# A change to a kernel

A Trainium2 kernel in raw Bass. Each change is traced through the code before it is run; then its result is given, and at the end why.

## The inputs

From the reference program:

~~~python
D_MODEL = 1024
BATCH = 1
SEQ = 512
DEPTH = 1
N_META = 16
GLA_H = 4
GLA_DK = D_MODEL // 2 // GLA_H
GLA_DV = D_MODEL // GLA_H
GLA_LR = 16
GLA_TAU = 16.0
GLA_CHUNK = 64
DSA_H = 16
DSA_DH = D_MODEL // DSA_H
DSA_Q_LORA = D_MODEL // 4
DSA_KV_LAT = D_MODEL // 8
IDX_H = 8
IDX_D = 64
TOPK_MAX = 256
QBLK = 128
ML_H = 4
ML_DK = D_MODEL // 2 // ML_H
ML_DV = D_MODEL // ML_H
ML_CONV = 4
ML_CHUNK = 64
T5_BUCKETS = 32
T5_MAX_DIST = 128
D_FF = 4 * D_MODEL
EPS = 1e-6
NEG = -1e30
COL_SPLITS = (
    GLA_H * GLA_DK, GLA_H * GLA_DK, GLA_H * GLA_DV, GLA_H * GLA_DV, GLA_LR,
    DSA_Q_LORA, DSA_KV_LAT, IDX_D, IDX_H,
    ML_H * ML_DK, ML_H * ML_DK, ML_H * ML_DV, ML_H * ML_DV, ML_H, ML_H,
    D_MODEL, D_MODEL, D_MODEL,
)
N_COLS = sum(COL_SPLITS)
kernel_name = "hybrid_gla_dsa_mlstm_trunk"
~~~

The reference program's inputs, by name, type and shape:

~~~text
x: float32 [1, 512, 1024]
meta_tokens: float32 [16, 1024]
t5_bias: float32 [32, 16]
g_pre_mix: float32 [1, 1024]
w_in: float32 [1, 1024, 9696]
b_in: float32 [1, 9696]
w_gla_a2: float32 [1, 16, 512]
b_gla_a: float32 [1, 512]
g_gla_head: float32 [1, 256]
w_br_gla: float32 [1, 1024, 1024]
g_dsa_q: float32 [1, 256]
w_dsa_uq: float32 [1, 256, 2048]
w_idx_q: float32 [1, 256, 512]
g_dsa_kv: float32 [1, 128]
w_dsa_uv: float32 [1, 16, 128, 64]
idx_ln_g: float32 [1, 64]
idx_ln_b: float32 [1, 64]
w_br_dsa: float32 [1, 1024, 1024]
ml_conv: float32 [1, 4, 1024]
ml_f_bias: float32 [1, 4]
g_ml_head: float32 [1, 256]
w_br_ml: float32 [1, 1024, 1024]
w_out: float32 [1, 1024, 1024]
g_post_mix: float32 [1, 1024]
g_pre_mlp: float32 [1, 1024]
w_up: float32 [1, 1024, 4096]
w_down: float32 [1, 4096, 1024]
g_post_mlp: float32 [1, 1024]
~~~

## The kernel

This version passes the check below. Parts that the changes do not touch are left out, as marked.

~~~python
import concourse.bass as bass
from concourse import mybir
from contextlib import ExitStack
FP32 = mybir.dt.float32
F32R = mybir.dt.float32r
BF16 = mybir.dt.bfloat16
U32 = mybir.dt.uint32
ACT = mybir.ActivationFunctionType
ALU = mybir.AluOpType
D = 1024
SEQ = 512
META = 16
ALL = META + SEQ
HALF = ALL // 2
P = 128
KT = D // P
QT = SEQ // P
HEADS = 4
DK = D // 2 // HEADS
DV = D // HEADS
DSA_H = 16
IDX_H = 8
TOPK = 128
FF = 4 * D
FT = FF // P
BUCKETS = 32
LINE = 655
LPITCH = 656
EPS = 1e-6
BIG = 1e30
MARK = -3e38
TILE_AT = [0, 112, 240, 368, 496]
TILE_ROWS = [112, 128, 128, 128, META]
TILE_KEYS = [128, 256, 384, 512, ALL]
BIAS_AT = [368, 256, 128, 0]
LEVELS = [64, 32, 16, 8, 4, 2, 1]
FROM = [0, P - META, 2 * P - META, 3 * P - META]
DIAG = [P - META, P, P, P + META]
NRAW = 3
NHL = 4
CH = 1024
PIECE = CH // 4
C_GQ, C_GK, C_GV, C_GR, C_GA = 0, 512, 1024, 2048, 3072
C_CQ, C_CKV, C_IK, C_IW = 3088, 3344, 3472, 3536
C_MQ, C_MK, C_MV, C_MO, C_MI, C_MF = 3544, 4056, 4568, 5592, 6616, 6620
C_GATE = 6624
ROWS = {}
ROW_LIST = []
def _rows():
    at = 0
    for name, n, src in [
        ("gq", 4, "b_in"), ("gk", 4, "b_in"), ("gv", 8, "b_in"), ("gr", 8, "b_in"), ("cq", 2, "b_in"), ("ckv", 1, "b_in"),
        ("ik", 1, "b_in"), ("mq", 4, "b_in"), ("mk", 4, "b_in"), ("mv", 8, "b_in"), ("mo", 8, "b_in"), ("gate", 24, "b_in"),
        ("a2", 4, "b_gla_a"), ("hg", 2, "g_gla_head"),
        ("hm", 2, "g_ml_head"), ("dq", 2, "g_dsa_q"), ("dkv", 1, "g_dsa_kv"), ("ig", 1, "idx_ln_g"),
        ("ib", 1, "idx_ln_b"), ("fb", 1, "ml_f_bias"), ("cv", 32, "ml_conv"),
    ]:
        ROWS[name] = at
        ROW_LIST.append((name, n, src))
        at += n
    return at
NROW = _rows()
COLUMNS = {"gq": C_GQ, "gk": C_GK, "gr": C_GR, "cq": C_CQ, "ckv": C_CKV, "mq": C_MQ, "mk": C_MK,
           "mo": C_MO, "gate": C_GATE}
WIDTHS = {"ig": 64, "ib": 64}
JOINED = {"gq": 24, "cq": 3, "mq": 24}
FOLLOWS = ("gk", "gv", "gr", "ckv", "mk", "mv", "mo")
def row_sources(a, name, count, src):
    if name == "ik":
        return [((0, at), a[src][0:1, c0:c0 + n]) for at, c0, n in JOINT]
    if name == "fb":
        return [((0, 64), a[src][0:1, 0:HEADS])]
    w = WIDTHS.get(name, P)
    if src == "ml_conv":
        return [((0, 0), a[src][0].rearrange("k (t p) -> (k t) p", p=P))]
    if name in FOLLOWS:
        return []
    c0 = COLUMNS.get(name, 0)
    count = JOINED.get(name, count)
    part = a[src][0, c0:c0 + count * w].rearrange("(t p) -> t p", p=w)
    if w == 64:
        return [((0, 0), part), ((0, 64), part)]
    return [((0, 0), part)]
NROWDMA = 20
JOINT = [(0, C_IK, 64), (64, C_MI, HEADS), (64 + HEADS, C_IW, 32 - HEADS), (96, C_MF, HEADS), (96 + HEADS, C_GA, 32 - HEADS)]
SCORE_FILL = {1: ["uq4"], 3: ["uq5"], 5: ["uq6"], 7: ["uq7"], 9: ["uq8", "mo0"], 11: ["uq9"], 13: ["uq10"], 15: ["uq11"],
              17: ["uq12", "mo1"], 19: ["uq13"], 21: ["uq14"], 23: ["uq15", "mo2"]}
TAIL_FILL = ["mo3"]
GROUP_FILL = ["gb2", "gb3", "gb4", "gb5", "gb6", "gb7", "mo4", "mo5", "mo6"]
LAST_FILL = "mo7"
RANKED_EARLY = 11
class Tile:
    def __init__(self, kind, m=P, kt=KT, both=False, rhs="x", off=0, width=P):
        self.kind, self.m, self.kt, self.both, self.rhs, self.off, self.width = kind, m, kt, both, rhs, off, width
def plan():
    chunks, tiles = [], {}
    state = {"done": 0, "slot": 0, "freed": [0, 0]}
    def tile(name, use, new=0, kind="F", **k):
        t = Tile(kind, **k)
        t.chunks = list(use)
        t.slot = state["slot"]
        state["slot"] ^= 1
        t.need = state["freed"][t.slot]
        state["freed"][t.slot] += 1
        t.freed = state["freed"][t.slot]
        state["done"] += 1
        t.val = state["done"]
        tiles[name] = t
        for c in t.chunks[:new]:
            chunks[c]["end"] = t.val
        return t
    def chunk(src, c0, ncol, kt=KT, k0=0):
        chunks.append(dict(src=src, c0=c0, n=ncol, kt=kt, k0=k0, end=None))
        return len(chunks) - 1
    def feature(name, src, c0, m=P, kt=KT, both=False, rhs="x"):
        c = chunk(src, c0, m, kt)
        tile(name, [c], 1, kind="F", m=m, kt=kt, both=both, rhs=rhs, off=0, width=m)
    def turned(name, v):
        tile(f"{name}T{v}", [], 0, kind="T")
    feature("cq0", "w_in", C_CQ)
    state["slot"] = 0
    feature("cq1", "w_in", C_CQ + P)
    tiles["cq1"].need = 0
    feature("ik", "w_in", None, both=True)
    feature("ckv", "w_in", C_CKV, both=True)
    for m in range(2):
        feature(f"gb{m}", "w_in", C_GATE + D + m * P)
    c = chunk("w_idx_q", 0, 512, 2)
    for m in range(4):
        tile(f"iq{m}", [c], int(m == 3), kind="F", m=P, kt=2, both=False, rhs="cq", off=m * P, width=512)
    latents = {}
    def query(h):
        if h // 4 not in latents:
            latents[h // 4] = chunk("w_dsa_uq", h // 4 * 512, 512, 2)
        tile(f"uq{h}", [latents[h // 4]], int(h % 4 == 3), kind="F", m=P, kt=2, both=False, rhs="cq", off=h % 4 * P, width=512)
    def gate(name):
        m = int(name[2:])
        feature(name, "w_in", (C_MO if name[:2] == "mo" else C_GATE + D) + m * P)
    for v in SCORE_FILL:
        for name in SCORE_FILL[v]:
            query(int(name[2:])) if name[:2] == "uq" else gate(name)
    for name in TAIL_FILL:
        gate(name)
    for h in range(4):
        query(h)
    for name in GROUP_FILL:
        gate(name)
    gate(LAST_FILL)
    for m in range(8):
        feature(f"yb{m}", "w_br_dsa", m * P, rhs="y")
    def gla(h):
        feature(f"gq{h}", "w_in", C_GQ + h * DK)
        if h == 1:
            turned("gv0", 0)
        feature(f"gk{h}", "w_in", C_GK + h * DK, both=True)
        if h == 1:
            turned("gv0", 1)
        tile(f"gg{h}", [], 0, kind="G")
    def pairs(name, c0, h):
        for v in range(2):
            feature(f"{name}{2 * h + v}", "w_in", c0 + (2 * h + v) * P)
    def gates(name, c0, m0, m1):
        for m in range(m0, m1):
            feature(f"{name}{m}", "w_in", c0 + m * P)
    def value(name, c0, h, v):
        feature(f"{name}{h}{v}", "w_in", c0 + (2 * h + v) * P, both=True)
    gla(0)
    value("gv", C_GV, 0, 0)
    value("gv", C_GV, 0, 1)
    for h in range(HEADS):
        if h + 1 < HEADS:
            gla(h + 1)
        else:
            gates("ta", C_GATE, 0, 2)
        pairs("gr", C_GR, h)
        if h + 1 < HEADS:
            value("gv", C_GV, h + 1, 0)
            value("gv", C_GV, h + 1, 1)
            turned(f"gv{h + 1}", 0)
            turned(f"gv{h + 1}", 1)
    gates("ta", C_GATE, 2, 8)
    for m in range(8):
        feature(f"ya{m}", "w_br_gla", m * P, rhs="y")
    feature("mq0", "w_in", C_MQ, both=True)
    feature("mk0", "w_in", C_MK, both=True)
    value("mv", C_MV, 0, 0)
    value("mv", C_MV, 0, 1)
    for h in range(HEADS):
        more = h + 1 < HEADS
        if more:
            feature(f"mq{h + 1}", "w_in", C_MQ + (h + 1) * DK, both=True)
        else:
            gates("tc", C_GATE + 2 * D, 0, 1)
        if h == 0:
            turned("mv0", 0)
        turned(f"mv{h}", 1)
        if more:
            feature(f"mk{h + 1}", "w_in", C_MK + (h + 1) * DK, both=True)
            value("mv", C_MV, h + 1, 0)
            turned(f"mv{h + 1}", 0)
            value("mv", C_MV, h + 1, 1)
        else:
            gates("tc", C_GATE + 2 * D, 1, 2)
    gates("tc", C_GATE + 2 * D, 2, 8)
    for m in range(8):
        feature(f"yc{m}", "w_br_ml", m * P, rhs="y")
    for hf in range(2):
        for n in range(4):
            c = chunk("w_out", hf * 512, 512, 2, 2 * n)
            tile(f"out{hf}_{n}", [c], 1, kind="O")
            state["slot"] ^= 1
            state["freed"][tiles[f"out{hf}_{n}"].slot] -= 1
    state["slot"] = 0
    for m in range(FT):
        feature(f"up{m}", "w_up", m * P, rhs="n")
    for hf in range(2):
        for n in range(FT // 2):
            c = chunk("w_down", hf * 512, 512, 2, 2 * n)
            tile(f"down{hf}_{n}", [c], 1, kind="O")
            state["slot"] ^= 1
            state["freed"][tiles[f"down{hf}_{n}"].slot] -= 1
    real, held = [], [None] * NHL
    for n, c in enumerate(chunks):
        if c is None:
            continue
        c["r"] = len(real)
        c["raw"] = c["r"] % NRAW
        c["hl"] = n % NHL
        c["after"] = held[c["hl"]]
        held[c["hl"]] = c["end"]
        real.append(c)
    total = [0] * NRAW
    for c in real:
        total[c["raw"]] += 16 * (len(JOINT) if c["c0"] is None else 1)
        c["load"] = total[c["raw"]]
    return chunks, real, tiles
def build(nc, a, line, scratch, rows, out):
    chunks, real, tl = plan()
    ctx = ExitStack()
    with ctx:
        def sb(name, shape, dt=FP32):
            return ctx.enter_context(nc.sbuf_tensor(name, shape, dt))
        def sem(name):
            return ctx.enter_context(nc.semaphore(name))
        def region(offset, specs):
            with ExitStack() as r:
                if offset:
                    r.enter_context(nc.sbuf_tensor(f"below_{specs[0][0]}", [P, offset // 4], FP32))
                return [r.enter_context(nc.sbuf_tensor(n, sh, dt)) for n, sh, dt in specs]
        wraw = sb("wraw", [P, NRAW, CH])
        whi = sb("whi", [P, NHL, CH], F32R)
        wlo = sb("wlo", [P, NHL, CH], F32R)
        ident = sb("ident", [P, P])
        identb = sb("identb", [P, P], BF16)
# ... lines 255 to 264 left out
        XO = 0
        MIXO = XO + 2 * KT * ALL * 4
        YO = MIXO + KT * SEQ * 4
        LO = YO + DSA_H * SEQ * 4
        PTO = LO + 4 * ALL * 4
        KVO = PTO + (2 * QT + 1) * 2 * P * 4
# ... lines 271 to 279 left out
        hold = nc.dram_tensor("hold", (KT, P, SEQ), FP32).ap()
        (table4,) = region(YO, [("table4", [P, 2, ALL], FP32)])
        QO = KVO + (ALL + QT * P + P) * 4 + QT * ALL * 2 + 3 * 72 * 4 + 2 * P * 4
        SO = QO + DSA_H * SEQ * 4
# ... lines 284 to 298 left out
        AO = YO + 2 * KT * SEQ * 4
# ... lines 300 to 304 left out
        BO = AO + (2 * SEQ * 2 + 2 * ALL + 2 * SEQ + 2 * ALL + 2 * QT * DV + 2 * DV + QT * SEQ + SEQ + 2 * SEQ + SEQ + 2 * SEQ + 2 * P) * 4
# ... lines 306 to 323 left out
        GR = slice(64, 64 + HEADS)
        um = um_[GR, :]
        u, lf, bcum, M, fbias = small[GR, :], lf_[GR, :], bcum_[GR, :], M_[GR, :], fbias_[GR, :]
        NO = XO + 2 * KT * SEQ * 4
        nh, nl = region(NO, [("nh", [P, KT, SEQ], F32R), ("nl", [P, KT, SEQ], F32R)])
        UO = NO + 2 * KT * SEQ * 4
# ... lines 330 to 335 left out
        def gate_store(m):
            return [vh[:, 0, 0:2, :].rearrange("p a b -> p (a b)"), vh[:, 0, 2:4, :].rearrange("p a b -> p (a b)"),
                    kh[:, 0, 0:SEQ], qh[:, 0, :], vT[:, 0, 0:SEQ], vT[:, 1, 0:SEQ], AT[:, 0, :], AT[:, 1, :]][m]
        def Ls(v):
            return L[:, v % 6, :] if v % 6 < 4 else rl[:, v % 6 - 4, :]
        GP = [ctx.enter_context(nc.psum_tensor(f"GP{i}", [P, 1024], FP32)) for i in range(2)]
        PA = [ctx.enter_context(nc.psum_tensor(f"PA{i}", [P, 1024], FP32)) for i in range(2)]
        def bank(i):
            return PA[i // 2][:, (i % 2) * SEQ:(i % 2 + 1) * SEQ]
        def halves(ps, n=P):
            return ps[0:n, :].rearrange("p (a b) -> p a b", a=2)[:, :, 0:HALF]
        def two(t, n=P):
            return t[0:n, 0:ALL].rearrange("p (a b) -> p a b", a=2)
        def accumulators(name, hf, t):
            pair = GP if hf else PA
            return pair[t // 2][:, (t % 2) * SEQ:(t % 2 + 1) * SEQ]
        def cc(name, k=0, n=P):
            return col[0:n, ROWS[name] + k:ROWS[name] + k + 1]
# ... lines 354 to 394 left out
        ROUNDS = TOPK // 8 + 1
        SCORES = (QT - 1) * IDX_H
        WIO = 768
        IWR = slice(64, 96)
        WTO = 704
        GROUPS = QT * NHEADS2 + 1
        TAIL = GROUPS - 1
        def pt_d_after(g):
            return max(g + 1 - 2 * NHEADS2, 0)
        NORM_A = 2 * NHEADS2
        def pt_a_after(g):
            return g + 1 + (g == TAIL)
        def pairs_of(t, g):
            return t.rearrange("p (s n) -> p s n", s=2)[:, :, 0:TILE_ROWS[g // NHEADS2]]
# ... lines 409 to 505 left out
        def _(act):
            n = [0]
            def seq(ins):
                n[0] += 1
                ins.then_inc(act_c, 1)
                act.wait_ge(act_c, n[0])
            def lnexp():
                nc.scalar.preload_act_table_set("natural_log_exp_and_others")
            def inv_root(t, src, width, wait=False, add=True):
                seq(nc.scalar.activation(t, src, ACT.Ln, bias=eps[0:t.shape[0], :] if add else 0.0, scale=1.0 / width))
                return nc.scalar.activation(t, t, ACT.Exp, scale=-0.5)
            def ready(name):
                t = tl[name]
                act.wait_ge(gemm_done, t.val)
                return GP[t.slot]
            def whole(name):
                act.wait_ge(gfree[tl[name].slot], tl[name].freed)
# ... lines 523 to 528 left out
            def input_norm(t):
                src = X[:, t, :] if t < QT else Xm[:, :]
                n_ = src.shape[0]
                act.wait_ge(ld_x[t], 16)
                seq(nc.scalar.activation(junk[0:n_, :], src, ACT.Square, accum_out=ss[0:n_, t:t + 1]))
                inv_root(ss[0:n_, t:t + 1], ss[0:n_, t:t + 1], D, wait=True).then_inc(rs_ok, 1)
            def input_high(t):
                if t == QT:
                    act.wait_ge(xt_ps, KT + 1)
                    nc.scalar.activation(xh[:, :, 0:META], PA[1][:, 0:KT * META].rearrange("p (k m) -> p k m", m=META),
                                         ACT.Copy).then_inc(xh_ok, 1)
                    return
                for hf in range(2):
                    act.wait_ge(xt_ps, 2 * t + hf + 1)
                    nc.scalar.activation(xh[:, 4 * hf:4 * hf + 4, META + t * P:META + (t + 1) * P],
                                         bank(2 * (t % 2) + hf).rearrange("p (f n) -> p f n", n=P), ACT.Copy).then_inc(xh_ok, 1)
# ... lines 545 to 553 left out
            def gate_b(m):
                nc.scalar.activation(mix[:, m, :], ready(f"gb{m}")[:, 0:SEQ], ACT.Identity, bias=cc("gate", 8 + m)).then_inc(gfree[tl[f"gb{m}"].slot], 1)
# ... lines 556 to 580 left out
            def index_query(m):
                nc.scalar.activation(qi[:, m, :], ready(f"iq{m}")[:, 0:SEQ], ACT.Copy, scale=0.125).then_inc(gfree[tl[f"iq{m}"].slot], 1)
# ... lines 583 to 589 left out
            def hold_in(m):
                if m:
                    act.wait_ge(hold_out, 16 * m)
                nc.scalar.activation(stage[:, :], ready(f"mo{m}")[:, 0:SEQ], ACT.Identity, bias=cc("mo", m)).then_inc(gfree[tl[f"mo{m}"].slot], 1)
            def hold_away(m):
                whole(f"mo{m}")
                act.dma_start(hold[m], stage[:, :]).then_inc(hold_out, 16)
            def query(h):
                nc.scalar.activation(qlat[:, h, :], ready(f"uq{h}")[:, 0:SEQ], ACT.Copy, scale=-float(P) ** -0.5).then_inc(gfree[tl[f"uq{h}"].slot], 1)
# ... lines 599 to 625 left out
            def exps(v):
                i = v // DSA_H
                r, w = TILE_ROWS[i] if i < QT else P, TILE_KEYS[i]
                act.wait_ge(lg_mn, v + 1)
                nc.scalar.activation(Ls(v)[0:r, 0:w], Ls(v)[0:r, 0:w], ACT.Exp, bias=low[0:r, v:v + 1], scale=-1.0,
                                     accum_out=psm[0:r, v:v + 1]).then_inc(p_exp, 1)
            def normalised(g):
                i = g // NHEADS2
                r, w = TILE_ROWS[i], TILE_KEYS[i]
                act.wait_ge(rc_ok, g + 1)
                for v in (2 * g, 2 * g + 1):
                    nc.scalar.activation(Ls(v)[0:r, 0:w], Ls(v)[0:r, 0:w], ACT.Copy, scale=prec[0:r, v:v + 1]).then_inc(p_nrm_a, 1)
# ... lines 638 to 690 left out
            def gate_of(h):
                ps = ready(f"gg{h}")
                if h:
                    act.wait_ge(gg_l, h)
                    act.wait_ge(G_ok, h)
                nc.scalar.activation(two(gch), halves(ps), ACT.Abs, bias=cc("a2", h)).then_inc(gg_a, 1)
                act.wait_ge(gg_a, h + 1)
                seq(nc.scalar.activation(gch[:, :], gch[:, :], ACT.Exp, scale=-1.0))
                nc.scalar.activation(gch[:, :], gch[:, :], ACT.Ln, bias=1.0).then_inc(gg_l, 1)
            def level(h, l):
                k = len(LEVELS) * h + l
                act.wait_ge(lv_w, k + 1)
                n_ = SEQ // 2 if LEVELS[l] == 1 else SEQ
                nc.scalar.activation(E[:, 0:n_], E[:, 0:n_], ACT.Exp, scale=1.0 / 16.0).then_inc(lv_e, 1)
# ... lines 705 to 715 left out
            def off_out(h):
                act.wait_ge(od_ps, 3 * h + 1)
                nc.scalar.activation(keysT, bank(0).rearrange("p (t n) -> p t n", t=QT), ACT.Copy).then_inc(od_ev, 1)
            def head_square(k, src):
                nc.scalar.activation(sqo[:, :, :], src, ACT.Square).then_inc(av_sq, 1)
            def head_norm(k):
                act.wait_ge(av_ss, k + 1)
                inv_root(rso[:, :], bank(2), DV).then_inc(av_rs, 1)
            def raw(h, v):
                m = 2 * h + v
                ps = ready(f"gr{m}")
                if h:
                    act.wait_ge(silu_ok, 2 * h)
                nc.scalar.activation(gtmp[:, v, :], ps[:, 0:SEQ], ACT.Identity, bias=cc("gr", m)).then_inc(gfree[tl[f"gr{m}"].slot], 1)
            def sigmoids(h):
                for v in range(2):
                    whole(f"gr{2 * h + v}")
                    if h:
                        act.wait_ge(y_ok, 2 * h)
                    nc.scalar.activation(sgate[:, v, :], gtmp[:, v, :], ACT.Sigmoid).then_inc(sg_ok, 1)
                lnexp()
            def gate_in(name, at, m):
                ps = ready(f"{name}{m}")
                nc.scalar.activation(gate_store(m), ps[:, 0:SEQ], ACT.Identity, bias=cc("gate", at + m)).then_inc(gfree[tl[f"{name}{m}"].slot], 1)
            def gates(name):
                for m in range(KT):
                    whole(f"{name}{m}")
                    nc.scalar.activation(gate_store(m), gate_store(m), ACT.Sigmoid).then_inc(gate_ok, 1)
                lnexp()
            def high_parts(base, h):
                for v in range(2):
                    m = 2 * h + v
                    act.wait_ge(y_ok, base + m + 1)
                    nc.scalar.activation(yh[:, m, :], on[:, v, :], ACT.Copy).then_inc(ms_ok, 1)
            def squared(h):
                act.wait_ge(av_ps, h + 1)
                head_square(h, PA[0][:, :].rearrange("p (a b) -> p a b", a=2))
            def value_in(name, h, v):
                if h:
                    act.wait_ge(gemm_done, tl[f"{name}{h - 1}T{v}"].val)
                t = tl[f"{name}{h}{v}"]
                nc.scalar.activation(two(vT[:, v, :]), halves(ready(f"{name}{h}{v}")), ACT.Identity,
                                     bias=cc(name, 2 * h + v)).then_inc(gfree[t.slot], 1)
            def values_copied(h):
                ps = ready(f"gv{h}T1")
                nc.scalar.activation(vh[:, h % 2, :, P:DV], ps[:, 0:SEQ].rearrange("p (t n) -> p t n", t=QT), ACT.Copy)
                nc.scalar.activation(vm[0:META, h % 2, P:DV], ps[0:META, SEQ:SEQ + P], ACT.Copy).then_inc(gfree[tl[f"gv{h}T1"].slot], 1)
# ... lines 763 to 765 left out
            for h in range(HEADS):
                last = h == HEADS - 1
                level(h, 0)
                if h:
# ... lines 770 to 772 left out
                if h:
                    head_norm(h - 1)
                if last:
                    gate_in("ta", 0, 0)
                level(h, 2)
                if h == 0:
                    values_copied(0)
                if last:
                    gate_in("ta", 0, 1)
                else:
# ... lines 783 to 791 left out
                off(h)
                if last:
                    gate_in("ta", 0, 2)
                off_out(h)
                if not last:
                    value_in("gv", h + 1, 0)
                sigmoids(h)
                if not last:
                    value_in("gv", h + 1, 1)
                if last:
                    gate_in("ta", 0, 3)
                    gate_in("ta", 0, 4)
# ... lines 804 to 820 left out
            def conv_in(h, q):
                k = 2 * h + q
                ps = ready(f"m{'qk'[q]}{h}")
                act.wait_ge(zpad, 1)
                if k:
                    act.wait_ge(cv_ok, k)
                nc.scalar.activation(zc[:, 3:3 + ALL].rearrange("p (a b) -> p a b", a=2), halves(ps), ACT.Identity,
                                     bias=cc(f"m{'qk'[q]}", h)).then_inc(gfree[tl[f"m{'qk'[q]}{h}"].slot], 1)
            def conv_sig(h, q):
                k = 2 * h + q
                act.wait_ge(cv_ok, k + 1)
                if k:
                    act.wait_ge(qk_ok, k)
                nc.scalar.activation(sgc[:, :], cv[:, :], ACT.Sigmoid).then_inc(cs_ok, 1)
            def fetch_maxima(h):
                if h:
                    act.wait_ge(md_ok, h)
                    act.wait_ge(w_ok, 8 * h)
                act.wait_ge(rows_out, 32)
                act.dma_start(Mb[:, :], rows[0, h:h + 1, META:ALL].broadcast_to([P, SEQ])).then_inc(mb_ok, 16)
            def maxima(h):
                if h:
                    act.wait_ge(dn_ok, h)
                act.dma_start(emn[:, :], rows[1, h:h + 1, META:ALL].broadcast_to([P, SEQ])).then_inc(em_in, 16)
                act.wait_ge(mb_ok, 16 * (h + 1))
                act.wait_ge(uT_ok, 2)
                if h:
                    act.wait_ge(at_ok, 5 * h)
                act.wait_ge(md_ok, h + 1)
                nc.scalar.activation(Wt[:, :], Mt[:, :], ACT.Exp, bias=uTt[:, h:h + 1], scale=-1.0).then_inc(w_ok, 1)
            def floor_of(h):
                act.wait_ge(em_in, 16 * (h + 1))
                nc.scalar.activation(emn[:, :], emn[:, :], ACT.Exp).then_inc(em_ok, 1)
            def decay(h, j):
                if j >= 2:
                    act.wait_ge(at_ok, 5 * h + j - 1)
                at, d = FROM[j], DIAG[j]
                nc.scalar.activation(Wd[:, j % 2, 0:d], Md[:, at:at + d], ACT.Exp, bias=uT[:, j, h:h + 1], scale=-1.0).then_inc(w_ok, 1)
                if j < QT - 1:
                    nc.scalar.activation(Wd[:, j % 2, d:SEQ - at], Mb[:, at + d:SEQ], ACT.Exp, bias=uT[:, j, h:h + 1],
                                         scale=-1.0).then_inc(w_ok, 1)
            def fetch_gates(h):
                act.wait_ge(y_ok, 8 + 2 * h)
                act.wait_ge(hold_out, 16 * KT)
                act.dma_start(sgate[:, :, :], hold[2 * h:2 * h + 2].rearrange("v p n -> p v n")).then_inc(ld_mo, 16)
            def out_gate(h, v):
                act.wait_ge(ld_mo, 16 * (h + 1))
                nc.scalar.activation(sgate[:, v, :], sgate[:, v, :], ACT.Sigmoid).then_inc(mo_sig, 1)
# ... lines 869 to 875 left out
            def head_squares(h):
                act.wait_ge(av_ps, HEADS + h + 1)
                nc.scalar.activation(sqo[:, :, :], PA[0][:, :].rearrange("p (a b) -> p a b", a=2), ACT.Square).then_inc(av_sq, 1)
                act.wait_ge(dn_ok, h + 1)
                nc.scalar.activation(gtmp[:, 1, :], gtmp[:, 0, :], ACT.Square, scale=(2 * EPS) ** 0.5).then_inc(dn_sq, 1)
            def head_root(h):
                act.wait_ge(av_ss, HEADS + h + 1)
                inv_root(rso[:, :], bank(2), DV, add=False).then_inc(av_rs, 1)
# ... lines 884 to 932 left out
            def first_half(k, t, src):
                seq(nc.scalar.activation(jk[:, :], src, ACT.Square, accum_out=ssf[:, k, t, 0:1]))
                return nc.scalar.activation(ssf[:, k, t, 0:1], ssf[:, k, t, 0:1], ACT.Identity, bias=eps[:, :], scale=1.0 / D)
            def root(k, t, src):
                seq(nc.scalar.activation(jk[:, :], src, ACT.Square, accum_out=ssf[:, k, t, 1:2]))
                seq(nc.scalar.activation(ssf[:, k, t, 0:1], ssf[:, k, t, 1:2], ACT.Ln, bias=ssf[:, k, t, 0:1], scale=1.0 / D))
                return nc.scalar.activation(ssf[:, k, t, 0:1], ssf[:, k, t, 0:1], ACT.Exp, scale=-0.5)
# ... lines 940 to 942 left out
            def projected(t):
                act.wait_ge(tok_done, t + 1)
                act.wait_ge(h0_ss, t + 1)
                root(0, t, accumulators("out", 1, t)).then_inc(o_ss, 1)
            def high_norm(t):
                for hf in range(2):
                    act.wait_ge(nt_ps, 2 * t + hf + 1)
                    nc.scalar.activation(nh[:, 4 * hf:4 * hf + 4, t * P:(t + 1) * P],
                                         accumulators("out", hf, t).rearrange("p (f n) -> p f n", n=P), ACT.Copy).then_inc(nh_ok, 1)
            def residual(t):
                act.wait_ge(h_ok, 2 * t + 1)
                seq(first_half(1, t, hres[:, t, 0:SEQ]))
                if t == QT - 1:
                    high_norm(t)
                act.wait_ge(h_ok, 2 * t + 2)
                seq(root(1, t, hres[:, t, SEQ:D]))
                nc.scalar.activation(dg[:, t, :], ident[:, :], ACT.Copy, scale=ssf[:, 1, t, 0:1]).then_inc(dg_ok, 1)
# ... lines 960 to 970 left out
            def hidden_high(k):
                act.wait_ge(U_ok, k % FT + 1)
                if k >= 4:
                    act.wait_ge(gemm_done, tl[f"down{(k - 4) // FT}_{(k - 4) % FT // 2}"].val)
                nc.scalar.activation(uh[:, k % 4, :], U[:, k % FT, :], ACT.Copy).then_inc(uh_ok, 1)
# ... lines 976 to 992 left out
        def _(dve):
            n = [0]
            def seq(ins):
                n[0] += 1
                ins.then_inc(dve_c, 1)
                dve.wait_ge(dve_c, n[0])
            def ready(name):
                t = tl[name]
                dve.wait_ge(gemm_done, t.val)
                return GP[t.slot]
            def whole(name):
                dve.wait_ge(gfree[tl[name].slot], tl[name].freed)
            def twice(out_, meta, signal):
                nc.vector.tensor_copy(out_.rearrange("p (a b) -> p a b", a=2),
                                      meta.unsqueeze(1).broadcast_to([meta.shape[0], 2, META])).then_inc(signal, 1)
# ... lines 1008 to 1110 left out
            def ranked_after(g):
                return min(RANKED_EARLY + 2 * g + max(g - 8, 0) // 2, len(rest))
# ... lines 1113 to 1126 left out
            def inverted(g):
                r = TILE_ROWS[g // NHEADS2]
                dve.wait_ge(p_exp, 2 * g + 2)
                nc.vector.reciprocal(prec[0:r, 2 * g:2 * g + 2], psm[0:r, 2 * g:2 * g + 2]).then_inc(rc_ok, 1)
            def normalised(g):
                i = g // NHEADS2
                r, w = TILE_ROWS[i] if i < QT else P, TILE_KEYS[i]
                dve.wait_ge(p_exp, 2 * g + 2)
                seq(nc.vector.reciprocal(prec[0:r, 2 * g:2 * g + 2], psm[0:r, 2 * g:2 * g + 2]))
                for v in (2 * g, 2 * g + 1):
                    ts(Ls(v)[0:r, 0:w], Ls(v)[0:r, 0:w], prec[0:r, v:v + 1], None, ALU.mult).then_inc(p_nrm, 1)
# ... lines 1138 to 1173 left out
            def values(name, h, v):
                ps, c = ready(f"{name}{h}T{v}"), slice(v * P, (v + 1) * P)
                nc.vector.tensor_copy(vh[:, h % 2, :, c], ps[:, 0:SEQ].rearrange("p (t n) -> p t n", t=QT))
                nc.vector.tensor_copy(vm[0:META, h % 2, c], ps[0:META, SEQ:SEQ + P]).then_inc(gfree[tl[f"{name}{h}T{v}"].slot], 1)
            def q_in(h):
                ts(qg[:, h % 2, :, 0:P], ready(f"gq{h}")[:, 0:SEQ].rearrange("p (t n) -> p t n", t=QT), cc("gq", h), DK ** -0.5, ALU.add, ALU.mult).then_inc(gfree[tl[f"gq{h}"].slot], 1)
            def k_in(h):
                ts(two(kh[:, h % 2, :]), halves(ready(f"gk{h}")), cc("gk", h), None, ALU.add).then_inc(gfree[tl[f"gk{h}"].slot], 1)
            def forget(h):
                ps = ready(f"gg{h}")
                g0 = G[:, h % 2, :]
                dve.wait_ge(gg_l, h + 1)
                ts(two(g0), halves(ps), cc("a2", h), 0.0, ALU.add, ALU.min).then_inc(gfree[tl[f"gg{h}"].slot], 1)
            def forget_sums(h):
                g0 = G[:, h % 2, :]
                whole(f"gg{h}")
                seq(tt(gch[:, :], g0, gch[:, :], ALU.subtract))
                nc.vector.tensor_tensor_scan(g0[:, 0:META], ones[:, 0:META], gch[:, 0:META], 0.0, ALU.mult, ALU.add)
                for i in range(QT):
                    s0 = slice(META + i * P, META + (i + 1) * P)
                    ins = nc.vector.tensor_tensor_scan(g0[:, s0], ones[:, :], gch[:, s0], 0.0, ALU.mult, ALU.add)
                ins.then_inc(G_ok, 1)
            def parts(t, B):
                v = t.rearrange("p (n two b) -> p n two b", two=2, b=B)
                return v[:, :, 0, :], v[:, :, 1, :]
            def lv_write(h, l):
                B = LEVELS[l]
                lo_, up = parts(G[:, h % 2, META:ALL], B)
                N = SEQ // (2 * B)
# ... lines 1203 to 1212 left out
            def lv_mul(h, l):
                B = LEVELS[l]
# ... lines 1215 to 1230 left out
            def lv_select(h, l):
# ... lines 1232 to 1237 left out
                if l < len(LEVELS) - 1:
                    B = LEVELS[l]
# ... lines 1240 to 1275 left out
            def sum_squares(k):
                dve.wait_ge(av_sq, k + 1)
                tt(sqo[:, 0, :], sqo[:, 0, :], sqo[:, 1, :], ALU.add).then_inc(sum_sq, 1)
            def scaled(k, gname, src):
                dve.wait_ge(av_rs, k + 1)
                for v in range(2):
                    stt(on[:, v, :], src(v), cc(gname, v), rso[:, :], ALU.mult, ALU.mult).then_inc(on_ok, 1)
            def silus(h):
                for v in range(2):
                    m = 2 * h + v
                    dve.wait_ge(sg_ok, m + 1)
                    tt(sgate[:, v, :], gtmp[:, v, :], sgate[:, v, :], ALU.mult).then_inc(silu_ok, 1)
            def branch_out(base, h):
                dve.wait_ge(on_ok, base + 2 * h + 2)
                for v in range(2):
                    if base:
                        dve.wait_ge(mo_sig, 2 * h + v + 1)
                    else:
                        dve.wait_ge(silu_ok, 2 * h + v + 1)
                    tt(on[:, v, :], on[:, v, :], sgate[:, v, :], ALU.mult).then_inc(y_ok, 1)
            def low_parts(base, h):
                for v in range(2):
                    m = 2 * h + v
                    dve.wait_ge(ms_ok, base + m + 1)
                    tt(yl[:, m, :], on[:, v, :], yh[:, m, :].bitcast(FP32), ALU.subtract).then_inc(yl_b, 1)
            def finish(h):
                if h:
                    dve.wait_ge(ms_ok, 2 * h)
                    dve.wait_ge(yl_b, KT + 2 * h)
                scaled(h, "hg", lambda v: bank(v))
                branch_out(0, h)
# ... lines 1307 to 1422 left out
            def masked(h):
                dve.wait_ge(mb_ok, 16 * (h + 1))
                tt(Md[:, :], Mb[:, :], later[:, :], ALU.add)
                tt(Mt[:, :], Mb[0:2 * META, SEQ - META:SEQ], later_t[:, :], ALU.add).then_inc(md_ok, 1)
            def weights_of(h, j):
                dve.wait_ge(s_ps, 4 * h + j + 1)
                if h and j == 0:
                    dve.wait_ge(av_ps, HEADS + h)
                b, w = bank((2 + j) % 4), SEQ - FROM[j]
                dve.wait_ge(w_ok, 8 * h + min(2 * j + 3, 8))
                tt(AT[:, j, 0:w], b[:, 0:w], Wd[:, j % 2, 0:w], ALU.mult).then_inc(at_ok, 1)
                if j == QT - 1:
                    tt(ATt[0:2 * META, :], b[0:2 * META, SEQ - META:SEQ], Wt[:, :], ALU.mult).then_inc(at_ok, 1)
            def weight_sums(h):
                dve.wait_ge(at_ok, 5 * h + 5)
                t = Wd[:, 0, :]
                seq(tt(t[:, FROM[1]:SEQ], AT[:, 0, FROM[1]:SEQ], AT[:, 1, 0:SEQ - FROM[1]], ALU.add))
                for j in (2, 3):
                    seq(tt(t[:, FROM[j]:SEQ], t[:, FROM[j]:SEQ], AT[:, j, 0:SEQ - FROM[j]], ALU.add))
                t = t[0:META, SEQ - META:SEQ]
                tt(t, t, ATt[0:META, :], ALU.add).then_inc(sum_w, 1)
            def denominator(h):
                dve.wait_ge(av_ps, HEADS + h + 1)
                dve.wait_ge(em_ok, h + 1)
                seq(tt(gtmp[:, 0, :], bank(3), emn[:, :], ALU.max))
                stt(gtmp[:, 0, :], bank(3), -1.0, gtmp[:, 0, :], ALU.mult, ALU.max).then_inc(dn_ok, 1)
            def head_sums(h):
                dve.wait_ge(av_sq, HEADS + h + 1)
                seq(tt(sqo[:, 0, :], sqo[:, 0, :], sqo[:, 1, :], ALU.add))
                dve.wait_ge(dn_sq, h + 1)
                seq(stt(sqo[:, 0, :], gtmp[:, 1, :], BIG, sqo[:, 0, :], ALU.min, ALU.add))
                seq(nc.vector.tensor_copy(sqr[:, 1, :], sqo[:, 0, :]))
                tt(sqr[:, 0, :], sqo[:, 0, :], sqr[:, 1, :].bitcast(FP32), ALU.subtract).then_inc(sum_sq, 1)
            def head_scaled(h):
                if h:
                    dve.wait_ge(ms_ok, 8 + 2 * h)
                    dve.wait_ge(yl_b, 2 * KT + 2 * h)
                scaled(HEADS + h, "hm", bank)
# ... lines 1461 to 1496 left out
            def add_to_residual(name, t, k, signal):
                for hf in range(2):
                    c = slice(hf * SEQ, (hf + 1) * SEQ)
                    seq(stt(xn[:, t, c], accumulators(name, hf, t), ssf[:, k, t, 0:1], gains[:, 0, c], ALU.mult, ALU.mult))
                    tt(hres[:, t, c], hres[:, t, c], xn[:, t, c], ALU.add).then_inc(signal, 1)
            def first_gained(t):
                dve.wait_ge(h0_ss, t + 1)
                tt(accumulators("out", 0, t), accumulators("out", 0, t), gains[:, 0, 0:SEQ], ALU.mult).then_inc(g0_ok, 1)
# ... lines 1505 to 1516 left out
            def low_norm(t):
                for hf in range(2):
                    dve.wait_ge(nh_ok, 2 * t + hf + 1)
                    c = slice(t * P, (t + 1) * P)
                    tt(nl[:, 4 * hf:4 * hf + 4, c], accumulators("out", hf, t).rearrange("p (f n) -> p f n", n=P),
                       nh[:, 4 * hf:4 * hf + 4, c].bitcast(FP32), ALU.subtract).then_inc(nl_ok, 1)
# ... lines 1523 to 1536 left out
            def hidden_low(k):
                dve.wait_ge(U_ok, k % FT + 1)
                dve.wait_ge(uh_ok, k + 1)
                tt(ul[:, k % 4, :], U[:, k % FT, :], uh[:, k % 4, :].bitcast(FP32), ALU.subtract).then_inc(ul_ok, 1)
# ... lines 1541 to 1562 left out
        def _(pe):
            mm = nc.tensor.matmul
            def rhs(kind, k):
                if kind == "x":
                    return xh[:, k, META:ALL], xl[:, k, META:ALL]
                h_, l_ = {"cq": (cqh, cql), "y": (yh, yl), "n": (nh, nl)}[kind]
                return h_[:, k, :], l_[:, k, :]
            def gemm(name, part=None):
# ... lines 1571 to 1604 left out
                if part != 0 and ks[-1] == t.kt - 1:
                    ins.then_inc(gemm_done, 1)
            def token_gemm(name, n, hf, parts, tiles=range(QT), last=False):
                c = chunks[tl[f"{name}{hf}_{n}"].chunks[0]]
                pe.wait_ge(split_done, c["r"] + 1)
                stop = n == (4 if name == "out" else FT // 2) - 1
                for k in range(2):
                    ah, al = parts(k)
                    for i in tiles:
                        for p_, (av, wt) in enumerate([(ah, whi), (ah, wlo), (al, whi)]):
                            ins = mm(accumulators(name, hf, i), av[:, i * P:(i + 1) * P], wt[:, c["hl"], k * SEQ:(k + 1) * SEQ],
                                     start=(n == 0 and k == 0 and p_ == 0), stop=(stop and k == 1 and p_ == 2))
                if last:
                    ins.then_inc(gemm_done, 1)
                return ins
            def transposed_in(t):
                pe.wait_ge(xn_ok, t + 1)
                if t >= 2:
                    pe.wait_ge(xl_ok, 2 * (t - 1))
                for hf in range(2):
                    for f in range(4):
                        ins = nc.tensor.transpose(bank(2 * (t % 2) + hf)[:, f * P:(f + 1) * P],
                                                  X[:, t, (4 * hf + f) * P:(4 * hf + f + 1) * P], ident[:, :])
                    ins.then_inc(xt_ps, 1)
            def warm(n, at):
                for _ in range(n):
                    mm(at, ones[:, :], ones[:, :], start=True, stop=True)
# ... lines 1632 to 1643 left out
            ins.then_inc(line_ps, 1)
            def half(name, hf, pairs, first, last):
                t = tl[name]
                s0 = chunks[t.chunks[0]]["hl"]
                at = int(name[2]) * SEQ + hf * 2 * P
                c = slice(at, at + 2 * P)
                tok = slice(META + hf * 2 * P, META + (hf + 1) * 2 * P)
                for k in range(KT):
                    for p_, (wt, xx) in enumerate(pairs):
                        ins = mm(GP[t.slot][:, c], wt[:, s0, k * P:(k + 1) * P], xx[:, k, tok],
                                 start=(first and k == 0 and p_ == 0), stop=(last and k == KT - 1 and p_ == len(pairs) - 1))
                return ins
            high, low = [(whi, xh), (whi, xl)], [(wlo, xh)]
# ... lines 1657 to 1672 left out
            def summed(ps, src):
                for b in range(2):
                    ins = mm(ps[:, b * SEQ:b * SEQ + HALF], ones[:, :], src[:, b * HALF:(b + 1) * HALF], start=True, stop=True)
                ins.then_inc(ssq_ps, 1)
            def evacuated(*names):
                for nm in names:
                    pe.wait_ge(gfree[tl[nm].slot], tl[nm].freed)
# ... lines 1680 to 1841 left out
            pe.wait_ge(yl_b, KT)
            gemm("yb0", 1)
            for m in range(1, KT):
                gemm(f"yb{m}")
            def level(h, l):
                k = 8 * h + l
                pe.wait_ge(lv_qk, 7 * h + l + 1)
                if l == len(LEVELS) - 1:
                    pe.wait_ge(lv_sel, k - 2)
                elif k >= 4:
                    pe.wait_ge(lv_sel, k - 3)
                if h and l == 0:
                    pe.wait_ge(on_ok, 2 * h)
                    pe.wait_ge(av_rs, h)
                for i in range(QT):
                    if l < len(LEVELS) - 1:
                        b = (7 * h + l) % 2
                        n_ = P - LEVELS[l]
                        ins = mm(bank(k % 4)[0:n_, i * 64:(i + 1) * 64], KL[:, b, i * P:i * P + n_], QL[:, b, i * 64:(i + 1) * 64],
                                 start=True, stop=True)
                    else:
                        w = P + P // 2
                        ins = mm(bank(2 + i // 2)[:, i % 2 * w:(i % 2 + 1) * w], kh[:, h % 2, META + i * P:META + (i + 1) * P],
                                 qg[:, h % 2, i, :], start=True, stop=True)
                ins.then_inc(lv_ps, 1 + (l == len(LEVELS) - 1))
            def weighted(h):
                for v in range(2):
                    for j in range(QT):
                        o_ = bank(v)[:, j * P:(j + 1) * P]
                        mm(o_, vh[:, h % 2, j, v * P:(v + 1) * P], AT[:, j, 0:P], start=True, stop=False)
                        ins = mm(o_, states[:, j, v * P:(v + 1) * P], QQ[:, j * P:(j + 1) * P], start=False, stop=True)
                return ins
            def squares(k):
                pe.wait_ge(sum_sq, k + 1)
                if k < HEADS:
                    mm(bank(2), ones[:, :], sqo[:, 0, :], start=True, stop=True).then_inc(av_ss, 1)
                else:
                    mm(bank(2), onesr[:, :], sqr[:, 1, :], start=True, stop=False)
                    mm(bank(2), onesr[:, :], sqr[:, 0, :], start=False, stop=True).then_inc(av_ss, 1)
            gemm("gq0")
            gemm("gk0")
            pe.wait_ge(ld_a, 32)
            pe.wait_ge(gla_c, 2)
            for nm in ("gg0", "gv00", "gv01"):
                gemm(nm)
            for h in range(HEADS):
                def nxt(kind, part=None):
                    if h + 1 < HEADS:
                        gemm(f"{kind[0:2]}{h + 1}{kind[2:]}", part)
                    elif kind != "gg":
                        gemm({"gq": "ta0", "gk": "ta1", "gv0": "ta2", "gv1": "ta3", "gvT0": "ta4"}[kind], part)
                evacuated(f"gq{h}", f"gk{h}")
                nxt("gq")
                if h:
                    squares(h - 1)
                else:
                    gemm("gv0T0")
                nxt("gk")
                if h == 0:
                    gemm("gv0T1")
                level(h, 0)
                nxt("gg")
                level(h, 1)
                gemm(f"gr{2 * h}", 0)
                level(h, 2)
                gemm(f"gr{2 * h}", 1)
                level(h, 3)
                gemm(f"gr{2 * h + 1}", 0)
                level(h, 4)
                gemm(f"gr{2 * h + 1}", 1)
                level(h, 5)
                nxt("gv0", 0)
                level(h, 6)
                nxt("gv0", 1)
                pe.wait_ge(lv_sel, 8 * h + 8)
                pe.wait_ge(od_q, 6 * h + 1)
                pe.wait_ge(km_ok, h + 1)
                nc.tensor.transpose(bank(0)[:, 0:P], km[:, h % 2, :], ident[:, :])
                for j in range(QT - 1):
                    ins = nc.tensor.transpose(bank(0)[:, (j + 1) * P:(j + 2) * P], KHt[:, META + j * P:META + (j + 1) * P], ident[:, :])
                ins.then_inc(od_ps, 1)
                nxt("gv1", 0)
                pe.wait_ge(od_ev, h + 1)
                evacuated(f"gv{h}T0", f"gv{h}T1")
                mm(bank(1)[:, 0:DV], keysT[:, 0, :], vm[:, h % 2, :], start=True, stop=True)
                for j in range(QT - 1):
                    o_ = bank(1 + (j + 1) // 2)[:, (j + 1) % 2 * DV:((j + 1) % 2 + 1) * DV]
                    ins = mm(o_, keysT[:, j + 1, :], vh[:, h % 2, j, :], start=True, stop=True)
                    if j % 2 == 0:
                        ins.then_inc(od_ps, 1)
                nxt("gv1", 1)
                nxt("gvT0")
                pe.wait_ge(od_q, 6 * h + 6)
                weighted(h).then_inc(av_ps, 1)
                if h + 1 < HEADS:
                    gemm(f"gv{h + 1}T1")
            gemm("ta5")
            squares(HEADS - 1)
            gemm("ta6")
            gemm("ta7")
            pe.wait_ge(yl_b, 2 * KT)
            for m in range(KT - 2):
                gemm(f"ya{m}")
            pe.wait_ge(u_ok, 1)
            idg = ident[GR, GR]
            for t in range(QT):
                nc.tensor.transpose(bank(0)[:, t * HEADS:(t + 1) * HEADS], u[:, t * P:(t + 1) * P], idg)
            nc.tensor.transpose(bank(0)[0:2 * META, QT * HEADS:(QT + 1) * HEADS], um, idg).then_inc(uT_ps, 1)
            for m in range(KT - 2, KT):
                gemm(f"ya{m}")
            gemm("mq0")
            gemm("mk0")
            for nm in ("mv00", "mv01"):
                gemm(nm)
            pe.wait_ge(M_ok, 1)
            pe.wait_ge(uT_ok, 2)
            def scores(h, j):
                if h and j == 1:
                    pe.wait_ge(dn_ok, h)
                if h and j == 2:
                    pe.wait_ge(on_ok, 2 * (HEADS + h))
                b = bank((2 + j) % 4)
                ins = mm(b[:, 0:SEQ - FROM[j]], kh[:, h % 2, j * P:(j + 1) * P], qh[:, h % 2, FROM[j]:SEQ], start=True, stop=True)
                if j == QT - 1:
                    ins = mm(b[:, SEQ - META:SEQ], km[:, h % 2, :], qh[:, h % 2, SEQ - META:SEQ], start=True, stop=True)
                ins.then_inc(s_ps, 1)
            def recalled(b, lhs, few):
                for j in range(QT):
                    mm(b[:, FROM[j]:SEQ], lhs(j), AT[:, j, 0:SEQ - FROM[j]], start=(j == 0), stop=False)
                return mm(b[:, SEQ - META:SEQ], few, ATt[:, :], start=False, stop=True)
            for h in range(HEADS):
                def nxt(kind, part=None):
                    if h + 1 < HEADS:
                        gemm(f"{kind[0:2]}{h + 1}{kind[2:]}", part)
                    else:
                        gemm({"mq": "tc0", "mk": "tc1", "mv0": "tc2", "mvT0": "tc3", "mv1": "tc4"}[kind], part)
                pe.wait_ge(qk_ok, 2 * h + 2)
                pe.wait_ge(km_ok, HEADS + h + 1)
                if h == 0:
                    pe.wait_ge(ml_c, 2)
                nxt("mq", 0)
                if h:
                    squares(HEADS + h - 1)
                nxt("mq", 1)
                if h:
                    pe.wait_ge(av_rs, HEADS + h)
                else:
                    gemm("mv0T0")
                scores(h, 0)
                scores(h, 1)
                gemm(f"mv{h}T1")
                nxt("mk")
                scores(h, 2)
                scores(h, 3)
                nxt("mv0")
                pe.wait_ge(at_ok, 5 * h + 5)
                evacuated(f"mv{h}T0", f"mv{h}T1")
                for v in range(2):
                    c = slice(v * P, (v + 1) * P)
                    recalled(bank(v), lambda j: vh[:, h % 2, j, c], vm[:, h % 2, c])
                mm(bank(3)[:, 0:FROM[1]], ones[:, :], AT[:, 0, 0:FROM[1]], start=True, stop=True)
                pe.wait_ge(sum_w, h + 1)
                mm(bank(3)[:, FROM[1]:SEQ], ones[:, :], Wd[:, 0, FROM[1]:SEQ], start=True, stop=True).then_inc(av_ps, 1)
                nxt("mvT0")
                nxt("mv1")
            squares(2 * HEADS - 1)
            for m in range(5, KT):
                gemm(f"tc{m}")
            pe.wait_ge(yl_b, 3 * KT)
            for m in range(KT):
                gemm(f"yc{m}")
            def mixed(n_):
                return lambda k: (mixh[:, 2 * n_ + k, :], mixl[:, 2 * n_ + k, :])
            pe.wait_ge(on_ok, 4 * HEADS)
            for n_ in range(4):
                pe.wait_ge(yl_b, 3 * KT + 2 * n_ + 2)
                token_gemm("out", n_, 0, mixed(n_), last=True)
            evacuated("yc6", "yc7")
            def transposed(t, which=range(2)):
                for hf in which:
                    pe.wait_ge(n_ok, 2 * t + hf + 1)
                    for f in range(4):
                        ins = nc.tensor.transpose(accumulators("out", hf, t)[:, f * P:(f + 1) * P],
                                                  xn[:, t, (4 * hf + f) * P:(4 * hf + f + 1) * P], ident[:, :])
                        if t == QT - 2 and hf == 0 and f == 0:
                            ins.then_inc(gemm_done, 1)
                    ins.then_inc(nt_ps, 1)
            def half(name, hf):
                t = tl[name]
                s0 = chunks[t.chunks[0]]["hl"]
                pe.wait_ge(gfree[t.slot], t.need)
                pe.wait_ge(split_done, chunks[t.chunks[0]]["r"] + 1)
                tok = slice(hf * 2 * P, (hf + 1) * 2 * P)
                for k in range(KT):
                    if hf and k == KT // 2:
                        pe.wait_ge(nl_ok, 8)
                    for p_, (wt, xx) in enumerate([(whi, nh), (whi, nl), (wlo, nh)]):
                        ins = mm(GP[t.slot][:, tok], wt[:, s0, k * P:(k + 1) * P], xx[:, k, tok],
                                 start=(hf == 0 and k == 0 and p_ == 0), stop=(hf == 1 and k == KT - 1 and p_ == 2))
                return ins
            for t in range(QT):
                for n_ in range(4):
                    ins = token_gemm("out", n_, 1, mixed(n_), tiles=[t])
                    if t == QT - 1 and n_ < 3:
                        ins.then_inc(gemm_done, 1)
                    if t >= 2 and n_ == 1:
                        transposed(t - 2)
                ins.then_inc(tok_done, 1)
            pe.wait_ge(tok_done, QT)
            transposed(2)
            pe.wait_ge(nl_ok, 4)
            half("up0", 0)
            transposed(3, [0])
            pe.wait_ge(nl_ok, 6)
            half("up1", 0)
            transposed(3, [1])
            pe.wait_ge(nl_ok, 7)
            half("up0", 1).then_inc(gemm_done, 1)
            pe.wait_ge(dg_ok, QT)
            for t in range(QT):
                ins = mm(accumulators("out", 0, 0)[:, t * P:(t + 1) * P], ones[:, :], dg[:, t, :], start=True, stop=True)
            ins.then_inc(rr_ps, 1)
            half("up1", 1).then_inc(gemm_done, 1)
            for m in range(2, FT):
                gemm(f"up{m}")
            def hidden(n_):
                return lambda k: (uh[:, (2 * n_ + k) % 4, :], ul[:, (2 * n_ + k) % 4, :])
            for n_ in range(FT // 2):
                pe.wait_ge(ul_ok, 2 * n_ + 2)
                token_gemm("down", n_, 0, hidden(n_), last=True)
            evacuated(f"up{FT - 1}", f"up{FT - 2}")
            for n_ in range(FT // 2 - 2):
                pe.wait_ge(ul_ok, FT + 2 * n_ + 2)
                token_gemm("down", n_, 1, hidden(n_), last=True)
            for t, n_ in [(0, 0), (1, 0), (0, 1), (1, 1), (2, 0), (2, 1), (3, 0), (3, 1)]:
                pe.wait_ge(ul_ok, 2 * FT - 2 + 2 * n_)
                ins = token_gemm("down", FT // 2 - 2 + n_, 1, hidden(FT // 2 - 2 + n_), tiles=[t])
                if n_:
                    ins.then_inc(tok_done, 1)
_INS = ["x", "meta_tokens", "t5_bias", "g_pre_mix", "w_in", "b_in", "w_gla_a2", "b_gla_a", "g_gla_head", "w_br_gla",
        "g_dsa_q", "w_dsa_uq", "w_idx_q", "g_dsa_kv", "w_dsa_uv", "idx_ln_g", "idx_ln_b", "w_br_dsa", "ml_conv",
        "ml_f_bias", "g_ml_head", "w_br_ml", "w_out", "g_post_mix", "g_pre_mlp", "w_up", "w_down", "g_post_mlp"]
def bucket_onehot():
    import numpy as np
    import math
    n = np.maximum(LINE - 1 - (P - 1) - np.arange(LINE), 0)
    nf = np.maximum(n, 1).astype(np.float32)
    half = BUCKETS // 2
    large = half + (np.log(nf / np.float32(half)) / np.float32(math.log(128 / half)) * np.float32(half)).astype(np.int32)
    b = np.where(n < half, n, np.minimum(large, BUCKETS - 1))
    return (np.arange(BUCKETS)[:, None] == b[None, :]).astype(np.float32)
def kernel(**inputs):
    import numpy as _np
    import concourse.bacc as _bacc
    from concourse.bass_utils import run_bass_kernel_spmd as _run
    nc = _bacc.Bacc("TRN2", target_bir_lowering=False, num_devices=1)
    arrays, aps = {}, {}
    for name in _INS:
        v = _np.ascontiguousarray(inputs[name])
        arrays[f"in_{name}"] = v
        aps[name] = nc.dram_tensor(f"in_{name}", v.shape, FP32, kind="ExternalInput").ap()
    v = bucket_onehot()
    arrays["in_onehot"] = v
    aps["onehot"] = nc.dram_tensor("in_onehot", v.shape, FP32, kind="ExternalInput").ap()
    line = nc.dram_tensor("bias_line", (DSA_H, LINE), FP32).ap()
    scratch = nc.dram_tensor("line_rows", (P, DSA_H, LPITCH), FP32).ap()
    rows = nc.dram_tensor("gate_rows", (2, HEADS, ALL), FP32).ap()
    out = nc.dram_tensor("out_h", (1, SEQ, D), FP32, kind="ExternalOutput").ap()
    build(nc, aps, line, scratch, rows, out)
    r = _run(nc, [arrays], core_ids=[0])
    return r.results[0]["out_h"]
~~~

## The check

Each version is built for the chip and then run in the instruction-level simulator with its race detector on. The run must end, and the outputs must be finite and agree with the reference within bounds. A version can fail by a data race, a semaphore race, a deadlock, NaN or inf, wrong values, a read of memory that it has not written, or a refusal by the build. The simulator fills memory that was never written with NaN and refuses most reads of bytes that still belong to an earlier tile. The race detector takes semaphore waits and drains, with what follows from them, as order. Queue order serves between TensorE's matmuls and transposes, except in the row-tile case below; on another engine it does not order a compute instruction's write after an earlier compute instruction's read, whatever the distance. It also counts as data races, when nothing orders them, two engines on one PSUM bank and 32-partition quadrant, reads included; two matmuls from different row tiles of one tiling mode into one bank and quadrant; and two Pool instructions in which different Q7 cores both read or both write the same 16 partitions, the cores being counted from each operand's start partition. A wait on an engine's compute instruction covers its earlier compute instructions. Most reads of SBUF or PSUM bytes last written under another tensor's name are refused, padding included.

## Change 1, to the kernel above

~~~diff
--- before.py
+++ after.py
@@ -37,7 +37,7 @@
 FROM = [0, P - META, 2 * P - META, 3 * P - META]
 DIAG = [P - META, P, P, P + META]
 NRAW = 3
-NHL = 4
+NHL = 3
 CH = 1024
 PIECE = CH // 4
 C_GQ, C_GK, C_GV, C_GR, C_GA = 0, 512, 1024, 2048, 3072
~~~

### Trace

1. The diff has one hunk. `NHL` goes from 4 to 3. It sizes `whi` and `wlo` (`[P, NHL, CH]`). In `plan()` it also sets `held = [None] * NHL`, `c["hl"] = n % NHL` and `c["after"] = held[c["hl"]]`. No PSUM bank, semaphore name or raw slot changes; `NRAW` stays 3.

2. Space and offsets. `whi` and `wlo` each lose 1024 * 4 = 4096 bytes per partition, 8192 together. The allocation shrinks. The regions use `below_` blocks relative to whatever was allocated first, so they shift down together. `CH` still holds one chunk (8 * 128 or 2 * 512 = 1024 columns). Closed: no slot index exceeds 2, because every `hl` is `n % 3` and the printed matmuls read `c["hl"]` or `chunks[...]["hl"]`.

3. What the ring means. Chunk n is split into slot n % 3 and carries `after`, the `end` of chunk n - 3. `end` is the `val` of the last tile that uses the chunk, a count of `gemm_done`. In `token_gemm` PE waits `split_done` >= `r` + 1 before reading. The splitting lines are not printed; `after` is the plan's only record of when the previous holder of a slot is released.

4. Shared latent chunks. Does a chunk live across too many others? The uq8..uq11 chunk A is followed by mo0, then the uq12..uq15 chunk B, then mo1. The chunk for mo1 takes A's slot with `after` = uq11's `val`, and uq11 precedes uq12 and mo1. B is followed by mo1, mo2 and mo3; mo3 takes B's slot after uq15, which precedes mo2 in `SCORE_FILL[23]`. Plan order satisfies these.

5. Start of the kernel. The `half` calls for cq0 and cq1 hold two chunks open at once, perhaps with others; the lines that issue them are left out (the body of gemm too), so nothing is decided there.

6. First output half. `token_gemm("out", n_, 0, mixed(n_), last=True)` increments `gemm_done` after every n_. Chunk out0_3 takes out0_0's slot, and out0_0 has already signalled. Then out1_0, out1_1 and out1_2 wait for out0_1, out0_2 and out0_3, each signalled. This half runs through.

7. Second output half. The loop is `for t in range(QT): for n_ in range(4): ins = token_gemm("out", n_, 1, mixed(n_), tiles=[t])`, t outermost. Each t needs all four chunks out1_0..out1_3. `gemm_done` rises only under `if t == QT - 1 and n_ < 3`. How many chunks must be resident during t = 0? Four, and there are three slots.

8. By hand, with out1_0 as chunk m and slot s = m % 3. Chunks m+1 and m+2 take the other two slots; out1_3 is chunk m+3 and takes slot s. Its `after` is `held[s]`, which is out1_0's `end`. Let V be out0_3's `val`; out1_0 is V+1, out1_1 V+2, out1_2 V+3 and out1_3 V+4. The `state["slot"]` adjustments do not change `done`. So the split of out1_3 may begin only at `gemm_done` >= V+1.

9. PE at t = 0: n_ = 0, 1 and 2 pass their `split_done` waits. At n_ = 3 it stands in `pe.wait_ge(split_done, c["r"] + 1)` for out1_3. `gemm_done` is V. Can anything else raise it? The next other increment in PE's queue is in `transposed` with `t == QT - 2`, called as `transposed(2)` after `tok_done` reaches QT; `transposed(t - 2)` inside the loop needs t >= 2. Both come later in PE's queue. V+1 comes from t = 3, n_ = 0, also behind the blocked wait. The split waits for PE and PE for the split.

10. Under 4 slots the same chunk took out0_3's slot with `after` = V, already signalled, so all four out1 chunks sat side by side. The old constant was exactly the loop's working set.

11. Could the splitter skip the `after` wait? Then it would overwrite slot s while t = 1 still needs out1_0, and its write would have no order against PE's reads. The plan computes `after` for each chunk as the release of its slot, so the wait is the consistent reading.

12. Later places. `half("up0", 0)` and `half("up1", 0)` hold two chunks open; up2 may take the third slot once out1_3's count arrives. The last down loop interleaves down1_14 and down1_15, two chunks, and fits in three slots. Neither adds a fault.

13. Weighing. The cycle in steps 8 and 9 occurs on every schedule, since both sides are fixed in program order. An overwrite would need a missing wait and ranks below it. The forecast is that the run stops at PE's `split_done` wait for out1_3 during t = 0 and never ends.

Verdict before the run: it deadlocks (chance of passing: 2 in 100).

### Result

The version deadlocked.

~~~text
DeadlockException: Deadlock detected!
simulate(): machine quiescent with 45 timeline(s) still parked — deadlock:
  core 0 I-10972: parked on SemWait { wait: SyncWait { sync_type: semaphore, id: 104, ant_name: Some("split_done"), wait_mode: sem_ge_imm, wait_value: Some(113), wait_reg: None }, receive_overhead_ns: 29 }
  core 0 I-1
~~~

## Trying a fix

Steps 7 to 9 found this fault. The cut message's `wait_value: Some(113)` on `split_done` is `r` + 1 for out1_3: 109 chunks precede out1_0, so out1_3 has `r` = 112. The repair must release out1_0 before out1_3 is read, keeping three slots.

~~~diff
--- before.py
+++ after.py
@@ -2024,5 +2024,5 @@
                         ins = nc.tensor.transpose(accumulators("out", hf, t)[:, f * P:(f + 1) * P],
                                                   xn[:, t, (4 * hf + f) * P:(4 * hf + f + 1) * P], ident[:, :])
-                        if t == QT - 2 and hf == 0 and f == 0:
+                        if t == QT - 3 and hf == 0 and f == 0:
                             ins.then_inc(gemm_done, 1)
                     ins.then_inc(nt_ps, 1)
@@ -2040,12 +2040,10 @@
                                  start=(hf == 0 and k == 0 and p_ == 0), stop=(hf == 1 and k == KT - 1 and p_ == 2))
                 return ins
+            for n_ in range(3):
+                token_gemm("out", n_, 1, mixed(n_), last=True)
             for t in range(QT):
-                for n_ in range(4):
-                    ins = token_gemm("out", n_, 1, mixed(n_), tiles=[t])
-                    if t == QT - 1 and n_ < 3:
-                        ins.then_inc(gemm_done, 1)
-                    if t >= 2 and n_ == 1:
-                        transposed(t - 2)
-                ins.then_inc(tok_done, 1)
+                token_gemm("out", 3, 1, mixed(3), tiles=[t]).then_inc(tok_done, 1)
+                if t >= 2:
+                    transposed(t - 2)
             pe.wait_ge(tok_done, QT)
             transposed(2)
~~~

Each of the first three chunks now serves all four `GP` banks and raises `gemm_done` before out1_3 is needed. The fourth count moves to `transposed(1)`, after the last out1_3 matmul, so the total stays four and up2's split need not wait for tile 2's transpose. Space is unchanged. The risk is that up3 and up4 now wait for up0 and up1; a left-out split placed ahead of the normalisation work could deadlock. A pass is still likelier. Chance of passing: 77 in 100.

The patched version passed the check.

The pass confirms that the `out1` cycle is gone and that the feared deadlock at up3 and up4 did not come; the patched version was not run on a chip. The patch cures the fault with three slots. Its price is a later signal in TensorE's order: the first `tok_done` follows thirteen of the sixteen chunk-by-tile products instead of four. No run tested the count's move to `transposed(1)` alone, so its need is not proven.

## Why change 1 failed

The rule that decides the case is the plan's `after`: a slot is refilled only after its holder's last use is counted in `gemm_done`. A consumer loop must therefore not need a new chunk before it has released the slot's old one. With four slots, out1_3 followed out0_3, whose count had already arrived. The cycle lies in program order and semaphores, so a chip would hang too (not run).

The trace in hindsight. The forecast before the first run was right. Steps 8 and 9 decided it, and the wait value agrees with their account of where TensorE stands.

Steps 3 and 11 rested on the unprinted splitter; the parked wait fits a splitter that honours `after`, so the overwrite in step 11 did not come first. Step 5 was left open on hidden lines. The blocked wait came long after the cq0 and cq1 chunks, so they did not deadlock, and the patched version runs the same three-slot ring. Step 12 named no second fault, and the pass agrees with it.

To carry over. When a ring of buffers is made smaller, count for each consumer loop how many chunks it must hold before its first release. If the outer loop revisits every chunk and releases only on its last trip, that count must not exceed the ring.
